# A change to a kernel

A Trainium2 kernel in raw Bass. Each change is traced through the code before it is run; then its result is given, and at the end why.

## The inputs

From the reference program:

~~~python
D_MODEL = 1024
BATCH = 1
SEQ = 256
DEPTH = 2
D_MIX = D_MODEL
D_FF = 2816
NORM_EPS = 1e-6
CONV_W = 4
A_WIDTH = 384
A_HEADS = 6
A_HEAD_DIM = A_WIDTH // A_HEADS
LRU_C = 8.0
B_WIDTH = 384
B_HEADS = 6
B_HEAD_DIM = B_WIDTH // B_HEADS
B_GROUPS = 2
B_STATE = 128
B_CHUNK = 128
B_CONV_DIM = B_WIDTH + 2 * B_GROUPS * B_STATE
B_IN = B_WIDTH + B_CONV_DIM + B_HEADS
C_WIDTH = 256
C_GROUPS = 4
C_GROUP_DIM = C_WIDTH // C_GROUPS
C_CHUNK = 128
IN_COLS = 2 * A_WIDTH + B_IN + 2 * C_WIDTH
RET_HEADS = 4
RET_QK_DIM = 128
RET_V_DIM = 128
RET_CHUNK = 128
MLA_HEADS = 8
MLA_NOPE = 64
MLA_ROPE = 32
MLA_V = 64
Q_LORA = 256
KV_LORA = 128
Q_BLOCK = 128
ROPE_THETA = 10000.0
EPS = 1e-6
RET_Q_W = RET_HEADS * RET_QK_DIM
RET_V_W = RET_HEADS * RET_V_DIM
IN_SPLITS = [RET_Q_W, RET_Q_W, RET_V_W, RET_V_W, Q_LORA, KV_LORA, MLA_ROPE]
IN_WIDTH = sum(IN_SPLITS)
IN_OFFSETS = list(np.cumsum(IN_SPLITS)[:-1])
MIX_WIDTH = RET_HEADS * RET_V_DIM + MLA_HEADS * MLA_V
def setup_inputs(seed=0):
    out = dict(first_inputs(seed))
    for name, value in second_inputs(seed + 1).items():
        if name != "x":
            out[name + "_2"] = value
    return out
def setup_inputs(seed=0):
    import zlib
    import numpy as np
    out = dict(_drawn_inputs(seed))
    spreads = {}
    factors = {'lru_b_r': 8.0,
     'lru_b_i': 8.0,
     'sgu_ln_g': 3.407,
     'sgu_ln_b': 8.0,
     'ffn1_norm_2': 8.0,
     'mix_norm_2': 4.255,
     'ret_head_norm_2': 8.0,
     'q_lat_norm_2': 8.0,
     'kv_lat_norm_2': 8.0,
     'qn_nope_2': 8.0,
     'qn_rope_2': 8.0,
     'kn_nope_2': 8.0,
     'kn_rope_2': 8.0,
     'ffn2_norm_2': 8.0}
    for name, (base, spread) in spreads.items():
        noise = np.random.default_rng([zlib.crc32(name.encode()), seed]).standard_normal(out[name].shape)
        drawn = base * np.exp(spread * noise) if base else spread * noise
        out[name] = __import__('jax').numpy.asarray(drawn.astype(out[name].dtype))
    for name, factor in factors.items():
        out[name] = (out[name] * factor).astype(out[name].dtype)
    return out
~~~

## The kernel

This version passes the check below. Parts that the changes do not touch are left out, as marked.

~~~python
import numpy as np
import concourse.bass as bass
import concourse.mybir as mybir
from concourse.alu_op_type import AluOpType as ALU
F32 = mybir.dt.float32
F32R = mybir.dt.float32r
I32 = mybir.dt.int32
ACT = mybir.ActivationFunctionType
AX = mybir.AxisListType
P = 128
T = 256
D = 1024
# ... lines 13 to 25 left out
STAGES = [("ffn", 0), ("mix1", 0), ("ffn", 1), ("ffn", 2), ("mix1", 1), ("ffn", 3),
          ("ffn", 4), ("mix2", 0), ("ffn", 5), ("ffn", 6), ("mix2", 1), ("ffn", 7)]
FFN_STAGE = [e for e, (k, _) in enumerate(STAGES) if k == "ffn"]
AFTER = ["mix1", "post", "mix1", "post", "mix2", "plain", "mix2", "end"]
LAST = CHUNKS - 1
# ... lines 31 to 35 left out
ADD_SCALE = {7: 0.5, 8: 1.0, 9: 0.5, 10: 0.5, 11: 1.0, 12: 0.5}
# ... lines 37 to 43 left out
def down_unit(e, j, i):
    return FIRST_UNIT[e] + 6 * j + 4 + i + (4 if j < LAST else 0)
# ... lines 46 to 67 left out
def turned_at(m, e, t, n):
    lo, hi = pieces(e, t)[n]
    bank = m.tr[t] if lo == 2 else m.acc[t][lo // 4]
# ... lines 71 to 82 left out
    at, out = 0, {}
# ... lines 84 to 102 left out
        at, n = CONST[name]
# ... lines 104 to 124 left out
    def up(self):
        self.raised += 1
        return self.sem, 1
    def at(self, n):
        return self.sem, n
class Steps:
    def __init__(self, nc, name, table, first):
        self.sem, self.name, self.table, self.first, self.raised = (
            nc.alloc_semaphore(name), name, table, first, 0)
# ... lines 134 to 137 left out
    def at(self, step, turn):
        return self.sem, 1 if self.first else self.table[self.name, step, turn]
class Signals:
    def __init__(self, nc, table, first):
# ... lines 142 to 156 left out
        self.stored = nc.alloc_semaphore("out_stored")
# ... lines 158 to 168 left out
        self.last_low = [Signal(nc, f"last_hidden_low_{t}") for t in two]
        self.acc_done = [Signal(nc, f"acc_done_{t}") for t in two]
# ... lines 171 to 174 left out
        self.x_ready = [Signal(nc, f"x_ready_{t}") for t in two]
# ... lines 176 to 184 left out
        self.vec = Steps(nc, "mixer_vector", table, first)
# ... lines 186 to 191 left out
class Memory:
    def __init__(self, nc):
# ... lines 194 to 202 left out
        self.gpre = self.C("gpre").rearrange("p (e k) -> p e k", e=len(STAGES))
# ... lines 204 to 210 left out
        self.cols = 15856
        self.scratch = sb("scratch", [P, self.cols])
        self.place = 0
        bank = [nc.alloc_psum_tensor(f"ps_{n}", [P, 512], F32)
                for n in ("acc00", "acc01", "acc10", "acc11", "gu0", "gu1", "tr0", "tr1")]
        self.acc = [[bank[0], bank[1]], [bank[2], bank[3]]]
        self.gu, self.tr = bank[4:6], bank[6:8]
# ... lines 218 to 221 left out
        self.hh = self.fr[:, 0:1024].rearrange("p (t n) -> p t n", t=4)
        self.hl = self.fr[:, 1024:2048].rearrange("p (t n) -> p t n", t=4)
# ... lines 224 to 231 left out
    def carve(self, at, *shape):
        n = int(np.prod(shape))
        assert at + n <= self.cols, (at, shape)
        a = self.scratch[:, at:at + n]
        self.place = at + n
# ... lines 237 to 241 left out
    def then(self, *shape):
        return self.carve(self.place, *shape)
    def C(self, name):
        at, n = CONST[name]
        return self.const[:, at:at + n]
    def p1(self, name):
        at, n = P1[name]
        return self.params[:, at:at + n]
    def p2(self, name):
        at, n = P2[name]
        return self.params[:, at:at + n]
class Mixer1:
    def __init__(self, m):
# ... lines 255 to 261 left out
        self.row = m.carve(m.place, D)
        self.conv = m.carve(m.place - D, 10, T)
# ... lines 264 to 272 left out
        self.sp = m.then(5, 15)
# ... lines 274 to 283 left out
class Mixer2:
    def __init__(self, m):
        self.gg = m.carve(0, 2, 512)
        self.turn = m.carve(0, 2, 512)
        at = m.place
# ... lines 289 to 295 left out
        q_at = m.place
        self.q, self.k = m.then(2, 768), m.then(2, 768)
        self.v = m.then(2, 512)
        qt_at = m.place
        self.row = m.carve(qt_at, D)
        self.q_t = m.carve(qt_at, 8, T)
        kt_at = m.place
        self.k_t = m.then(8, T)
        end = m.place
# ... lines 305 to 307 left out
        self.small = m.carve(m.cols - 240, 240)
        def cut(at, n):
            return self.small[:, at:at + n]
        assert end <= m.cols - 240, end
# ... lines 312 to 321 left out
        self.kr = m.carve(m.cols - 240 + 174, 2, 32)
        self.cT_h = m.fr[:, 0:768].rearrange("p (k t) -> p k t", k=3)
        self.cT_l = m.fr[:, 768:1536].rearrange("p (k t) -> p k t", k=3)
def tok(t):
    return slice(t * P, (t + 1) * P)
# ... lines 327 to 330 left out
def hidden_place(j, t):
    return 2 * (j % 2) + t
def both_places(j):
    return slice(2 * (j % 2), 2 * (j % 2) + 2)
# ... lines 335 to 343 left out
def load_first(engine, m, aps, k, half, landed):
    cols = slice(512 * k + 256 * half, 512 * k + 256 * half + 256)
    engine.dma_start(m.unit(0)[:, cols], aps["stream"][0, :, cols]).then_inc(landed, 16)
def tensor_program(nc, m, s, m1, m2):
    pe = nc.tensor
    ident = m.C("ident")
    def split_weights(u, lo, n):
        slot = u % RING
        return m.wh[:, slot, lo:lo + n], m.wl[:, slot, lo:lo + n]
    def product(out, xh, xl, weights, start, stop):
        wh, wl = weights
        pe.matmul(out, xh, wh, start=start, stop=False)
        pe.matmul(out, xh, wl, start=False, stop=False)
        return pe.matmul(out, xl, wh, start=False, stop=stop)
# ... lines 358 to 360 left out
    def turn_x(e, t, n):
        kind = STAGES[e][0]
        lo, hi = pieces(e, t)[n]
        if kind != "ffn":
            pe.wait_ge(*s.xn_ready[t].at(normed_count(e, t, n)))
        elif e:
            pe.wait_ge(*s.x_ready[t].at(2 * (e - 1) + lo // 4 + 1))
# ... lines 368 to 370 left out
        for k in range(lo, hi):
            p = pe.transpose(turned_at(m, e, t, n)[:, (k - lo) * P:(k - lo + 1) * P], source[:, t, k * P:(k + 1) * P], ident)
        p.then_inc(*s.x_turned[t].up())
    def gate_up(f, j, t, q):
        e = FFN_STAGE[f]
# ... lines 376 to 382 left out
        for kk in range(2):
            k = 2 * q + kk
            p = product(m.gu[t][:, :], m.xh[:, k, tok(t)], m.xl[:, k, tok(t)],
                        split_weights(u, 512 * kk, 512), k == 0, k == KD - 1)
# ... lines 387 to 392 left out
    def turn_last(f, t):
        pe.wait_ge(*s.hid_done[t].at(11 * f + LAST + 1))
        for i in range(2):
            p = pe.transpose(m.tr[t][:, i * P:(i + 1) * P], m.hid[:, t, i * P:(i + 1) * P], ident)
        p.then_inc(*s.turned[t].up())
    def down(f, j, t, half):
        place = hidden_place(j, t)
        if j < LAST:
            pe.wait_ge(*s.both_low.at(squared_count(f, j)))
        else:
            pe.wait_ge(*s.last_low[t].at(f + 1))
        for i in range(2):
            u = down_unit(FFN_STAGE[f], j, i)
            if half == 0 and (t == 0 or j in (0, LAST)):
                pe.wait_ge(*s.low_done.at(u + 1))
            p = product(m.acc[t][half][:, :], m.hh[:, place, tok(i)], m.hl[:, place, tok(i)],
                        split_weights(u, 512 * half, 512), j == 0 and i == 0, j == LAST and i == 1)
            if j == LAST and i == 1:
                p.then_inc(*s.acc_done[t].up())
# ... lines 412 to 417 stand in the diff
            pe.wait_ge(*s.x_split[t].at(piece_count(e, t, piece_of(e, t, q))))
        pe.wait_ge(*s.low_done.at(u + 1))
        for kk in range(2):
            k = 2 * q + kk
            p = product(out[:, 0:width], m.xh[:, k, tok(t)], m.xl[:, k, tok(t)],
                        split_weights(u, kk * width, width), k == 0, k == KD - 1)
        if q == 3:
            p.then_inc(*s.pe.done(*step))
            if t == 1:
                s.freed[u] = s.pe.at(*step)
        elif t == 1:
            release(p, u, s.unit_free)
    def out_part(e, t, u, n, xh, xl):
        if t == 0:
            pe.wait_ge(*s.low_done.at(u + 1))
        for half in range(2):
            p = product(m.acc[t][half][:, :], xh, xl, split_weights(u, 512 * half, 512), n == 0,
                        n == KD - 1)
            if n == KD - 1:
                p.then_inc(*s.acc_done[t].up())
                s.freed[u] = s.acc_done[t].at(s.acc_done[t].raised)
        if t == 1 and n < KD - 1:
            release(p, u, s.unit_free)
    def wake(n):
        pe.wait_ge(*s.setup.at(1))
        one = m.minus_half[:, 0:1]
        pe.matmul(m.tr[1][:, 0:n], one.broadcast_to([P, P]), one.broadcast_to([P, n]), start=True, stop=True)
    used = []
    def kind(t, k, of_x, of_weights):
        return pe.matmul(m.gu[t][:, :], of_x[:, k, tok(t)], of_weights[:, k // 2, 512 * (k % 2):512 * (k % 2) + 512],
# ... lines 448 to 500 left out
    def units(f, j, t, lo, hi):
        for q in range(lo, hi):
            gate_up(f, j, t, q)
    def steady(f):
        for j in range(1, LAST):
            for t in range(2):
                units(f, j, t, 0, 4)
            for t in range(2):
                down(f, j - 1, t, 0)
                down(f, j - 1, t, 1)
    def last_of_first(f):
        units(f, LAST, 0, 0, 4)
        units(f, LAST, 1, 0, 1)
        down(f, LAST - 1, 0, 0)
        turn_last(f, 0)
        down(f, LAST - 1, 0, 1)
        down(f, LAST, 0, 0)
        down(f, LAST, 0, 1)
        units(f, LAST, 1, 1, 4)
    def post(f, e):
        last_of_first(f)
        down(f, LAST - 1, 1, 0)
        down(f, LAST - 1, 1, 1)
# ... lines 524 to 527 left out
        down(f, LAST, 1, 0)
        down(f, LAST, 1, 1)
# ... lines 530 to 534 left out
    def plain(f, e):
        last_of_first(f)
        down(f, LAST - 1, 1, 0)
        turn_last(f, 1)
        down(f, LAST - 1, 1, 1)
        turn_x(e, 0, 0)
        turn_x(e, 0, 1)
        down(f, LAST, 1, 0)
        down(f, LAST, 1, 1)
        units(f + 1, 0, 0, 0, 2)
        turn_x(e, 1, 0)
        turn_x(e, 1, 1)
        units(f + 1, 0, 0, 2, 4)
        units(f + 1, 0, 1, 0, 4)
    def end(f, e):
        last_of_first(f)
        down(f, LAST - 1, 1, 0)
# ... lines 552 to 558 stand in the diff
        vu, tiles, out = zdt + 4, zdt + 8, zdt + 21
        done, A, V, G = s.pe.done, s.act, s.vec, s.pool
        conv = m1.conv
        def tile(n, out):
            u = tiles + n
            pe.wait_ge(*s.low_done.at(u + 1))
            wh, wl = split_weights(u, 0, 1024)
            for k in range(KD):
                w = slice(k * P, (k + 1) * P)
                pe.matmul(out, wh[:, w], m.xh[:, k, :], start=k == 0, stop=False)
                pe.matmul(out, wh[:, w], m.xl[:, k, :], start=False, stop=False)
                p = pe.matmul(out, wl[:, w], m.xh[:, k, :], start=False, stop=k == KD - 1)
            p.then_inc(*done(f"tile{n}", l))
# ... lines 572 to 576 left out
        def spatial():
# ... lines 578 to 582 left out
            out = m.tr[0].rearrange("p (t n) -> p t n", t=2)
# ... lines 584 to 587 left out
        def turn_spatial():
            for t in range(2):
                pe.wait_ge(*V.at(f"sg{t}", l))
            for j in range(2):
                for t in range(2):
                    p = pe.transpose(m.tr[1][:, j * T + t * P:j * T + (t + 1) * P], m1.sg[:, t, j * P:(j + 1) * P],
# ... lines 594 to 618 left out
        def chunk_scores():
            pe.wait_ge(*A.at("silu bc", l))
            pe.wait_ge(*V.at("sg low", l))
            for g in range(2):
                for c in range(2):
                    pe.matmul(m.tr[0][:, (2 * g + c) * P:(2 * g + c + 1) * P], conv[:, 3 + g, tok(c)],
                              conv[:, 5 + g, tok(c)], start=True, stop=True)
            for g in range(2):
                p = pe.transpose(m.tr[1][:, tok(g)], conv[:, 3 + g, 0:P], ident)
            p.then_inc(*done("cb", l))
        def turn_inputs(t):
            pe.wait_ge(*A.at("silu x", l))
            turn_three(lambda j: conv[:, 7 + j, tok(t)], m.gu[t], f"x turned{t}")
        def chunk_state():
            pe.wait_ge(*G.at("xdec", l))
            pe.wait_ge(*A.at("b_tok", l))
            for g in range(2):
                p = pe.matmul(m.tr[1][:, 192 * g:192 * g + 192], m1.b_tok[:, tok(g)],
                              m1.xdec[:, 192 * g:192 * g + 192], start=True, stop=True)
            p.then_inc(*done("state", l))
        def chunk_outputs(t):
# ... lines 640 to 642 left out
            for h in range(6):
                p = pe.matmul(m.gu[t][:, 64 * h:64 * h + 64], m1.diff[:, h, tok(t)],
                              m1.xdt[:, t, 64 * h:64 * h + 64], start=True, stop=True)
            p.then_inc(*done(f"y{t}", l))
        def from_state():
            pe.wait_ge(*A.at("state", l))
            pe.wait_ge(*V.at("cb", l))
            for g in range(2):
                p = pe.matmul(m.tr[0][:, 192 * g:192 * g + 192], conv[:, 5 + g, P:T],
                              m1.state[:, 192 * g:192 * g + 192], start=True, stop=True)
            p.then_inc(*done("y_off", l))
        def turn_normed(t):
            pe.wait_ge(*V.at(f"yn{t}", l))
            turn_three(lambda j: m1.y[:, t, j * P:(j + 1) * P], (m.tr[1], m.gu[0])[t], f"yn turned{t}")
        def zdt_part(t, q):
            part(e, t, zdt, q, ZDT_W, m.gu[t], True, (f"zdt{t}", l))
        def vu_part(t, q):
            part(e, t, vu, q, 512, m.tr[t], False, (f"vu{t}", l))
# ... lines 661 to 666 left out
        def output(t, n):
# ... lines 668 to 675 left out
            if k < 3:
                out_part(e, t, out + n, n, m.xh[:, k, tok(t)], m.xl[:, k, tok(t)])
            else:
                out_part(e, t, out + n, n, m1.mix_h[:, k - 3, tok(t)], m1.mix_l[:, k - 3, tok(t)])
        pe.wait_ge(s.const_loaded, 16)
        last_of_first(f)
        down(f, LAST - 1, 1, 0)
        down(f, LAST - 1, 1, 1)
# ... lines 684 to 687 left out
        down(f, LAST, 1, 0)
        down(f, LAST, 1, 1)
# ... lines 690 to 756 left out
    def mix2(f, e):
# ... lines 758 to 779 left out
        def turn_latent(t):
            pe.wait_ge(*V.at(f"lat{t}", turn))
            for j in range(3):
                p = pe.transpose(m.tr[t][:, j * P:(j + 1) * P], m2.lat[:, t, j * P:(j + 1) * P], ident)
            p.then_inc(*done(f"lat turned{t}", turn))
        def up_queries(t, i):
# ... lines 786 to 791 left out
            xh, xl = m2.cT_h[:, i, tok(t)], m2.cT_l[:, i, tok(t)]
            product(m.acc[0][0][:, :], xh, xl, split_weights(uq + i, 0, 512), i == 0, i == 1)
            p = product(m.acc[0][1][:, 0:256], xh, xl, split_weights(uq + i, 512, 256), i == 0, i == 1)
# ... lines 795 to 800 left out
        def up_keys(t):
# ... lines 802 to 805 left out
            xh, xl = m2.cT_h[:, 2, tok(t)], m2.cT_l[:, 2, tok(t)]
            product(m.acc[1][0][:, :], xh, xl, split_weights(uq + 2, 0, 512), True, True)
            p = product(m.acc[1][1][:, :], xh, xl, split_weights(uq + 2, 512, 512), True, True)
# ... lines 809 to 1026 left out
def scalar_program(nc, m, s, m1, m2, aps):
# ... lines 1028 to 1030 left out
    def split(n):
        for _ in range(n):
            u = at_unit[0]
            if u == UNITS:
                return
            act.wait_ge(*s.loaded(u))
            if u >= RING:
                act.wait_ge(*s.freed[u - RING])
            if gains[u]:
                e, k = gains[u]
                go(m.wh[:, u % RING, 0:512], m.unit(u)[:, 0:512], ACT.Copy, scale=m.gpre[:, e, k:k + 1])
                a = go(m.wh[:, u % RING, 512:1024], m.unit(u)[:, 512:1024], ACT.Copy,
                       scale=m.gpre[:, e, k + 1:k + 2])
            else:
                a = go(m.wh[:, u % RING, 0:widths[u]], m.unit(u)[:, 0:widths[u]], ACT.Copy)
            a.then_inc(*s.high_done.up())
            at_unit[0] += 1
# ... lines 1048 to 1051 left out
    def post_squares(e, t, half):
        scale = 1 / 16 if HALF_STEP[e] else 1 / 32
        act.wait_ge(*s.acc_done[t].at(2 * (e - 1) + half + 1))
        go(m.mg[:, t, 512 * half:512 * half + 512], m.acc[t][half][:, :], ACT.Square, scale=scale,
           accum_out=m.pss[:, t, half:half + 1]).then_inc(*s.post_squared[t].up())
    def x_squares(e, t, half):
        if e:
            act.wait_ge(*s.x_ready[t].at(2 * (e - 1) + half + 1))
# ... lines 1060 to 1062 left out
        go(m.mg[:, t, 512 * half:512 * half + 512], m.x[:, t, 512 * half:512 * half + 512], ACT.Square,
           scale=1 / 32, accum_out=m.xss[:, t, half:half + 1]).then_inc(*s.x_squared[t].up())
    def x_high(e, t, n):
        lo, hi = pieces(e, t)[n]
        act.wait_ge(*s.x_turned[t].at(piece_count(e, t, n)))
        go(m.xh[:, lo:hi, tok(t)], by_head(turned_at(m, e, t, n), hi - lo), ACT.Copy).then_inc(
            *s.x_high[t].up())
    def silu(f, j, t):
        act.wait_ge(*s.gu_done[t].at(11 * f + j + 1))
        if j == 0:
            act.wait_ge(*s.x_rms[t].at(FFN_STAGE[f] + 1))
        go(m.s[:, t, :], m.gu[t][:, 0:CW], ACT.Silu, scale=m.xr[:, t:t + 1]).then_inc(*s.silu_done[t].up())
    def last_high(f, t):
        act.wait_ge(*s.turned[t].at(f + 1))
        go(m.hh[:, hidden_place(LAST, t), :], m.tr[t][:, 0:CW], ACT.Copy).then_inc(*s.last_high[t].up())
    def both_high(f, j):
        act.wait_ge(*s.squared.at(squared_count(f, j)))
        go(m.hh[:, both_places(j), :], m.hid_t, ACT.Copy).then_inc(*s.both_high.up())
    def load_gain(e):
        if e:
            act.wait_ge(*s.x_ready[1].at(2 * e))
        act.dma_start(m.gpost[:, :], aps["post_gains"][e]).then_inc(s.post_gain_loaded, 16)
    def load_params(e):
        kind, l = STAGES[e]
        name, n = ("params1", P1_COLS) if kind == "mix1" else ("params2", P2_COLS)
        act.dma_start(m.params[:, 0:n], aps[name][l]).then_inc(s.params_loaded, 16)
    def load_row(e):
        mixer = m1 if STAGES[e][0] == "mix1" else m2
        act.dma_start(mixer.row, aps["gain_rows"][mixer_turn(e)]).then_inc(s.row_loaded, 16)
# ... lines 1092 to 1116 left out
    def steady(f):
        e = FFN_STAGE[f]
# ... lines 1119 to 1203 left out
    def mix1(f, e):
# ... lines 1205 to 1209 left out
        def gelu_vu(t):
            act.wait_ge(*E.at(f"vu{t}", l))
            go(m1.vu[:, t, :], m.tr[t][:, :], ACT.Gelu_apprx_tanh).then_inc(*done(f"vu{t}", l))
# ... lines 1213 to 1220 left out
        def softplus_exp():
            for step in ("dt0", "dt1", "sp lambda"):
                act.wait_ge(*V.at(step, l))
            go(m1.sp[:, 1, :], m1.sp[:, 0, :], ACT.Abs).then_inc(*done("sp abs", l))
            act.wait_ge(*s.act.at("sp abs", l))
            go(m1.sp[:, 1, :], m1.sp[:, 1, :], ACT.Exp, scale=-1.0).then_inc(*done("sp exp", l))
            go(m1.neg_a, m.p1("a_log"), ACT.Exp).then_inc(*done("neg_a", l))
        def softplus_ln():
            act.wait_ge(*V.at("sp one", l))
            go(m1.sp[:, 3, :], m1.sp[:, 2, :], ACT.Ln).then_inc(*done("sp ln", l))
# ... lines 1231 to 1234 left out
        def decay_steps(g):
            act.wait_ge(*V.at("cs", l))
            act.wait_ge(*E.at("heads", l))
            for h in range(2 * g, 2 * g + 2):
                bank = (m.acc[0][0], m.acc[0][1], m.acc[1][0])[h // 2]
                for c in range(2):
                    at = T * (h % 2) + P * c
                    a = go(m1.diff[:, h, tok(c)], bank[:, at:at + P], ACT.Relu, scale=-1.0,
# ... lines 1243 to 1248 left out
        def sg_high():
            act.wait_ge(*E.at("sg turned", l))
            go(m1.mix_h[:, 3:5, :], by_head(m.tr[1][:, :], 2), ACT.Copy).then_inc(*done("sg high", l))
# ... lines 1252 to 1280 left out
        def yn_high(t):
            act.wait_ge(*E.at(f"yn turned{t}", l))
            go(m1.mix_h[:, 0:3, tok(t)], by_head((m.tr[1], m.gu[0])[t][:, 0:384], 3),
# ... lines 1284 to 1292 left out
        def b_out():
            act.wait_ge(*E.at("cb", l))
            go(m1.b_tok, m.tr[1][:, 0:T], ACT.Copy).then_inc(*done("b_tok", l))
        def state_out():
            act.wait_ge(*E.at("state", l))
            go(m1.state, m.tr[1][:, 0:384], ACT.Copy).then_inc(*done("state", l))
# ... lines 1299 to 1305 left out
        split(1)
        silu(f, LAST, 0)
        last_high(f, 0)
        split(1)
        post_squares(e, 0, 0)
        post_squares(e, 0, 1)
        split(1)
        x_squares(e, 0, 0)
        x_squares(e, 0, 1)
        silu(f, LAST, 1)
        split(1)
        last_high(f, 1)
        split(1)
# ... lines 1319 to 1326 stand in the diff
        split(1)
        x_squares(e, 1, 0)
        x_squares(e, 1, 1)
        x_high(e, 1, 0)
        silu_z(0)
        table(GELU)
        x_high(e, 1, 1)
        split(1)
        split(1)
        split(1)
        split(1)
        gelu_vu(0)
        table(SILU)
# ... lines 1340 to 1422 left out
    def mix2(f, e):
# ... lines 1424 to 1431 left out
        def latent_high(t):
            act.wait_ge(*E.at(f"lat turned{t}", turn))
            for i in range(3):
                a = go(m2.cT_h[:, i, tok(t)], m.tr[t][:, i * P:(i + 1) * P], ACT.Copy,
# ... lines 1436 to 1455 left out
        def heads_out(t, banks, out, scale, wait, step):
            act.wait_ge(*E.at(wait, turn))
            for i in range(2):
                src = banks[i][0:96, :].rearrange("p (h t) -> p h t", h=4)
                a = go(out[0:96, 4 * i:4 * i + 4, tok(t)], src, ACT.Copy, **scale)
            a.then_inc(*done(step, turn))
        def queries_out(t):
            act.wait_ge(*V.at("gqk", turn))
            heads_out(t, m.acc[0] if t else m.tr, m2.q_t, {"scale": m2.gqk[0:96, 0:1]}, f"q turned{t}",
                      f"qT{t}")
        def keys_out(t):
            heads_out(t, m.acc[1] if t else m.tr, m2.k_t, {}, f"k turned{t}", f"kT{t}")
# ... lines 1468 to 1474 left out
        def weights_out(t, part):
            act.wait_ge(*E.at(f"p turned{t}{part}", turn))
            n = 4 // (t + 1)
            for i, bank in enumerate(m.tr):
# ... lines 1479 to 1481 left out
        def rotary_turned(t, which):
            name = ("rk", "rq")[which]
            act.wait_ge(*E.at(f"{name} turned{t}", turn))
            go((m2.rk_t, m2.rq_t)[which][:, :, tok(t)], by_head((m.acc[0] if t else m.tr)[which][:, :], 4),
# ... lines 1486 to 1493 left out
        def attended_high(t):
            act.wait_ge(*E.at(f"o turned{t}", turn))
            act.wait_ge(*E.at(f"rg{t}", turn))
            go(m.xh[:, 4:8, tok(t)], by_head((m.gu[0] if t else m.acc[1][0])[:, :], 4), ACT.Copy).then_inc(
                *done(f"o high{t}", turn))
        def retained_high(t):
            act.wait_ge(*E.at(f"y turned{t}", turn))
            act.wait_ge(*E.at(f"rg{t}", turn))
            go(m.xh[:, 0:4, tok(t)], by_head((m.gu[1] if t else m.acc[1][1])[:, :], 4), ACT.Copy).then_inc(
# ... lines 1503 to 1613 left out
    act.dma_start(m.const[:, 0:FIRST_CONST], aps["const"][:, 0:FIRST_CONST]).then_inc(s.first_const_loaded, 16)
    load_first(act, m, aps, 0, 0, s.first_landed)
    load_first(act, m, aps, 1, 0, s.loaded(0)[0])
# ... lines 1617 to 1619 left out
    for f, e in enumerate(FFN_STAGE):
        steady(f)
        {"mix1": mix1, "mix2": mix2, "post": post, "plain": plain, "end": end}[AFTER[f]](f, e + 1)
        assert f == LAST_FFN or at_unit[0] == FIRST_UNIT[FFN_STAGE[f + 1]] + 10, (f, at_unit[0])
def vector_program(nc, m, s, m1, m2):
    vec = nc.vector
    tt, ts, stt = vec.tensor_tensor, vec.tensor_scalar, vec.scalar_tensor_tensor
    widths, gains = unit_widths(), unit_gains()
    at_unit = [0]
    def split(n):
        for _ in range(n):
            u = at_unit[0]
            if u == UNITS:
                return
            w = widths[u]
            vec.wait_ge(*s.high_done.at(u))
            if gains[u]:
                e, k = gains[u]
                stt(m.wl[:, u % RING, 0:512], m.unit(u)[:, 0:512], m.gpre[:, e, k:k + 1],
                    m.wh[:, u % RING, 0:512].bitcast(F32), ALU.mult, ALU.subtract)
                v = stt(m.wl[:, u % RING, 512:1024], m.unit(u)[:, 512:1024], m.gpre[:, e, k + 1:k + 2],
                        m.wh[:, u % RING, 512:1024].bitcast(F32), ALU.mult, ALU.subtract)
            else:
                v = tt(m.wl[:, u % RING, 0:w], m.unit(u)[:, 0:w], m.wh[:, u % RING, 0:w].bitcast(F32),
                       ALU.subtract)
            v.then_inc(*s.low_done.up())
            at_unit[0] += 1
    def post_scale(e, t, half):
        vec.wait_ge(s.post_gain_loaded, 16 * e)
        vec.wait_ge(*s.post_squared[t].at(2 * (e - 1) + half + 1))
        cols = slice(512 * half, 512 * half + 512)
        tt(m.mg[:, t, cols], m.acc[t][half][:, :], m.gpost[:, cols], ALU.mult).then_inc(
            *s.post_scaled[t].up())
    def post_mean(e, t):
        vec.wait_ge(*s.post_squared[t].at(2 * e))
        ts(m.pm[:, t:t + 1], m.pss[:, t, 0:1], m.pss[:, t, 1:2], EPS * (4 if HALF_STEP[e] else 1), ALU.add,
           ALU.add).then_inc(*s.post_mean[t].up())
    def post_add(e, t, half):
        vec.wait_ge(*s.post_rms[t].at(e))
        vec.wait_ge(*s.post_scaled[t].at(2 * (e - 1) + half + 1))
        cols = slice(512 * half, 512 * half + 512)
        stt(m.x[:, t, cols], m.mg[:, t, cols], m.pr[:, t:t + 1], m.x[:, t, cols], ALU.mult,
            ALU.add).then_inc(*s.x_ready[t].up())
    def update(e, t, half):
        cols = slice(512 * half, 512 * half + 512)
# ... lines 1665 to 1670 stand in the diff
            *s.x_mean[t].up())
    def normed(e, t, n):
        lo, hi = pieces(e, t)[n]
        vec.wait_ge(*s.x_rms[t].at(e + 1))
        vec.wait_ge(s.row_loaded, 16 * (mixer_turn(e) + 1))
        row = (m1 if STAGES[e][0] == "mix1" else m2).row
        cols = slice(lo * P, hi * P)
        stt(m.mg[:, t, cols], m.x[:, t, cols], m.xr[:, t:t + 1], row[:, cols], ALU.mult, ALU.mult).then_inc(
            *s.xn_ready[t].up())
    def x_low(e, t, n):
        lo, hi = pieces(e, t)[n]
        vec.wait_ge(*s.x_high[t].at(piece_count(e, t, n)))
        tt(m.xl[:, lo:hi, tok(t)], by_head(turned_at(m, e, t, n), hi - lo),
           m.xh[:, lo:hi, tok(t)].bitcast(F32), ALU.subtract).then_inc(*s.x_split[t].up())
    def hidden(f, j, t):
        vec.wait_ge(*s.silu_done[t].at(11 * f + j + 1))
        stt(m.hid[:, t, :], m.gu[t][:, CW:2 * CW], m.xr[:, t:t + 1], m.s[:, t, :], ALU.mult,
# ... lines 1688 to 1695 left out
    def both_low(f, j):
        vec.wait_ge(*s.both_high.at(squared_count(f, j)))
        places = both_places(j)
        tt(m.hl[:, places, :], m.hid_t, m.hh[:, places, :].bitcast(F32), ALU.subtract).then_inc(*s.both_low.up())
    def last_low(f, t):
        vec.wait_ge(*s.last_high[t].at(f + 1))
        place = hidden_place(LAST, t)
        tt(m.hl[:, place, :], m.tr[t][:, 0:CW], m.hh[:, place, :].bitcast(F32), ALU.subtract).then_inc(
            *s.last_low[t].up())
# ... lines 1705 to 1707 left out
    def first_low():
        for k in range(2):
            at = slice(512 * k, 512 * k + 512)
            vec.wait_ge(*s.first_high[k].at(1))
            v = stt(m.wl[:, 0, at], m.unit(0)[:, at], m.gpre[:, 0, k:k + 1], m.wh[:, 0, at].bitcast(F32), ALU.mult,
# ... lines 1713 to 1751 left out
    def post(f, e):
# ... lines 1753 to 1756 left out
        last_low(f, 0)
# ... lines 1758 to 1766 left out
        last_low(f, 1)
# ... lines 1768 to 1784 left out
    def plain(f, e):
# ... lines 1786 to 1789 left out
        last_low(f, 0)
        split(1)
        update(e, 0, 0)
        update(e, 0, 1)
        split(1)
        hidden(f, LAST, 1)
        last_low(f, 1)
# ... lines 1797 to 1801 left out
        update(e, 1, 0)
        update(e, 1, 1)
# ... lines 1804 to 1806 left out
        x_mean(e, 1)
        x_low(e, 1, 1)
        hidden(f + 1, 0, 0)
        split(2)
        hidden(f + 1, 0, 1)
    def end(f, e):
        split(1)
        both_low(f, LAST - 1)
        split(1)
        hidden(f, LAST, 0)
        last_low(f, 0)
        update(e, 0, 0)
        update(e, 0, 1)
# ... lines 1820 to 1826 stand in the diff
        own = s.vec.at
        sp = [m1.sp[:, i, :] for i in range(5)]
        def dt(t):
            vec.wait_ge(*A.at(f"z{t}", l))
            tt(sp[0][:, 6 * t:6 * t + 6], m.gu[t][:, 384:390], m.p1("dt_bias"), ALU.add).then_inc(
                *done(f"dt{t}", l))
        def conv(n):
            taps, _, j, c = conv_params(n)
            vec.wait_ge(*A.at(f"conv{n}", l))
            for i in range(3):
                if i:
                    vec.wait_ge(*own(f"tap{n} {i - 1}", l))
                back = 3 - i
                v = stt(m1.conv[:, n, back:T], m.gu[(n + 3) % 2][:, 0:T - back],
                        m.p1(taps)[:, i * c + j:i * c + j + 1], m1.conv[:, n, back:T], ALU.mult, ALU.add)
                v.then_inc(*done(f"tap{n} {i}" if i < 2 else f"conv{n}", l))
        def softplus_in():
            ts(sp[0][:, 12:15], m.p1("lambda"), -1.0, None, ALU.mult).then_inc(*done("sp lambda", l))
        def softplus_one():
            vec.wait_ge(*A.at("sp exp", l))
            ts(sp[2], sp[1], 1.0, None, ALU.add).then_inc(*done("sp one", l))
            vec.wait_ge(*own("sp one", l))
            stt(sp[1], sp[2], -1.0, sp[1], ALU.add, ALU.subtract).then_inc(*done("sp lost", l))
        def softplus_sum():
            vec.wait_ge(*A.at("sp ln", l))
            vec.reciprocal(sp[2], sp[2]).then_inc(*done("sp inverse", l))
            vec.wait_ge(*own("sp inverse", l))
            tt(sp[1], sp[1], sp[2], ALU.mult).then_inc(*done("sp part", l))
            vec.wait_ge(*own("sp part", l))
            tt(sp[3], sp[3], sp[1], ALU.subtract).then_inc(*done("sp log", l))
            vec.wait_ge(*own("sp log", l))
            stt(sp[4], sp[0], 0.0, sp[3], ALU.max, ALU.add).then_inc(*done("sp", l))
            vec.wait_ge(*own("sp", l))
            vec.wait_ge(*A.at("neg_a", l))
            stt(m1.ad.rearrange("p (c h) -> p c h", c=2), sp[4][:, 0:12].rearrange("p (c h) -> p c h", c=2),
                -1.0, each(m1.neg_a, 2), ALU.mult, ALU.mult).then_inc(*done("ad", l))
            ts(m1.slope[:, 0, :], sp[4][:, 12:15], -8.0, None, ALU.mult)
            ts(m1.slope[:, 1, :], sp[4][:, 12:15], 8.0, None, ALU.mult).then_inc(*done("slope", l))
# ... lines 1865 to 1867 left out
        def lru_scale():
            vec.wait_ge(*A.at("a squared", l))
            stt(m1.r, m1.r, 1.0, m1.q, ALU.add, ALU.mult).then_inc(*done("one less a", l))
            vec.wait_ge(*own("one less a", l))
            ts(m1.r, m1.r, LN_MIN, None, ALU.max).then_inc(*done("lru scale", l))
        def lru_scan():
            vec.wait_ge(*G.at("lru input", l))
            for j in range(3):
                v = vec.tensor_tensor_scan(m1.r[:, j, :], m1.a[:, j, :], m1.i[:, j, :], 0.0, ALU.mult,
                                           ALU.add)
# ... lines 1878 to 1882 left out
        def masked_scores():
            vec.wait_ge(*E.at("cb", l))
            tt(m1.cb.rearrange("p g (c l) -> p (g c) l", c=2), by_head(m.tr[0][:, :], 4),
               each(m.C("upper"), 4), ALU.mult).then_inc(*done("cb", l))
        def x_steps(t):
            vec.wait_ge(*E.at(f"x turned{t}", l))
            x = by_head(m.gu[t][:, 0:384], 6)
            tt(by_head(m1.xdt[:, t, :], 6), x, spread(sp[4][:, 6 * t:6 * t + 6], 64), ALU.mult).then_inc(
# ... lines 1891 to 1896 left out
        def y_from_state():
# ... lines 1898 to 1900 left out
            tt(by_head(m1.xdec, 6), by_head(m.tr[0][:, 0:384], 6), spread(m1.ecs, 64),
# ... lines 1902 to 1904 left out
            tt(m1.xd[:, 1, :], m1.xd[:, 1, :], m1.xdec, ALU.add).then_inc(*done("xd sum", l))
        def y_out(t):
            vec.wait_ge(*own("xd sum" if t else "xd0", l))
            vec.wait_ge(*E.at(f"y{t}", l))
            tt(m1.y[:, t, :], m.gu[t][:, 0:384], m1.xd[:, t, :], ALU.add).then_inc(*done(f"y{t}", l))
        def y_mean(t):
            vec.wait_ge(*A.at(f"y squared{t}", l))
            ts(m1.yss[:, t, 1:2], m1.yss[:, t, 0:1], 1 / 384, EPS, ALU.mult, ALU.add).then_inc(
                *done(f"y mean{t}", l))
        def y_norm(t):
            vec.wait_ge(*G.at(f"y rms{t}", l))
            stt(m1.y[:, t, :], m1.y[:, t, :], m1.yss[:, t, 2:3], m.p1("ssd_norm"), ALU.mult,
                ALU.mult).then_inc(*done(f"yn{t}", l))
        def yn_low(t):
            vec.wait_ge(*A.at(f"yn high{t}", l))
            tt(m1.mix_l[:, 0:3, tok(t)], by_head((m.tr[1], m.gu[0])[t][:, 0:384], 3),
               m1.mix_h[:, 0:3, tok(t)].bitcast(F32), ALU.subtract).then_inc(*done(f"yn low{t}", l))
        def v_stats(t):
# ... lines 1923 to 1927 left out
            ts(m1.rstd[:, t, 0:1], m1.mv[:, t, 1:2], EPS, None, ALU.add).then_inc(*done(f"var{t}", l))
# ... lines 1929 to 1932 left out
        def gated(t):
            vec.wait_ge(*E.at("mixed", l))
            for g in range(4):
                c = slice(64 * g, 64 * g + 64)
                v = stt(m1.sg[:, t, c], m.tr[0][:, T * t + 64 * g:T * t + 64 * g + 64], m.p1("b_s")[:, g:g + 1],
                        m1.vu[:, t, 256 + 64 * g:256 + 64 * g + 64], ALU.add, ALU.mult)
            v.then_inc(*done(f"sg{t}", l))
        def sg_low():
            vec.wait_ge(*A.at("sg high", l))
            tt(m1.mix_l[:, 3:5, :], by_head(m.tr[1][:, :], 2), m1.mix_h[:, 3:5, :].bitcast(F32),
# ... lines 1943 to 1949 left out
        last_low(f, 0)
# ... lines 1951 to 1964 left out
        last_low(f, 1)
# ... lines 1966 to 2068 left out
    def mix2(f, e):
# ... lines 2070 to 2072 left out
        def latent_means(t):
            vec.wait_ge(*A.at(f"lat squared{t}", turn))
            ts(m2.lss[:, t, 0:1], m2.lss[:, t, 0:1], 1 / 256, EPS, ALU.mult, ALU.add)
            ts(m2.lss[:, t, 1:2], m2.lss[:, t, 1:2], 1 / 128, EPS, ALU.mult, ALU.add).then_inc(
# ... lines 2077 to 2089 left out
        def head_means(t):
# ... lines 2091 to 2094 left out
            vec.tensor_reduce(ss[:, 16:24], by_head(m2.q[:, t, 512:768], 8), AX.X, ALU.add).then_inc(
# ... lines 2096 to 2098 left out
            ts(ss[:, 16:25], ss[:, 16:25], 1 / 32, EPS, ALU.mult, ALU.add).then_inc(
# ... lines 2100 to 2113 left out
        def query_rope(t):
# ... lines 2115 to 2124 left out
            tt(q[:, :, 64:96], q[:, :, 64:96], turned, ALU.add).then_inc(*done(f"q{t}", turn))
        def key_rope(t):
# ... lines 2127 to 2134 left out
            tt(kr, a, b, ALU.add).then_inc(*done(f"kr{t}", turn))
# ... lines 2136 to 2146 left out
        def largest(t, part):
            n = (t + 1) * P
            lo, hi = (4 * part, 4 * part + 4) if t else (0, 8)
            vec.wait_ge(*own(f"scores{t}{part}", turn))
            vec.tensor_reduce(m2.mx[:, t, lo:hi], m2.s[t][:, lo:hi, 0:n], AX.X, ALU.max).then_inc(
                *done(f"top{t}{part}", turn))
            vec.wait_ge(*own(f"top{t}{part}", turn))
            ts(m2.mx[:, t, lo:hi], m2.mx[:, t, lo:hi], -1.0, None, ALU.mult).then_inc(
# ... lines 2155 to 2176 left out
        def retained_means(t):
            vec.wait_ge(*A.at(f"y squared{t}", turn))
            vec.tensor_reduce(m2.rss[:, t, :], by_head(m2.y[:, t, :], 4), AX.X, ALU.add).then_inc(
                *done(f"y sums{t}", turn))
            vec.wait_ge(*own(f"y sums{t}", turn))
            ts(m2.rss[:, t, :], m2.rss[:, t, :], 1 / 128, EPS, ALU.mult, ALU.add).then_inc(
# ... lines 2183 to 2288 left out
        update(e + 1, 1, 0)
        update(e + 1, 1, 1)
# ... lines 2291 to 2302 left out
    for f, e in enumerate(FFN_STAGE):
        steady(f)
        {"mix1": mix1, "mix2": mix2, "post": post, "plain": plain, "end": end}[AFTER[f]](f, e + 1)
def gpsimd_program(nc, m, s, m1, m2, aps):
# ... lines 2307 to 2317 left out
    def angles():
# ... lines 2319 to 2334 left out
        for i, quarter in ((0, 0.25), (1, 0.0)):
# ... lines 2336 to 2340 left out
            ts(turns, red, 1.0 / two_pi, quarter, ALU.mult, ALU.add).then_inc(*step.up())
            next_step()
            ts(turns, turns, magic, None, ALU.add).then_inc(*step.up())
            next_step()
            ts(turns, turns, -magic, None, ALU.add).then_inc(*step.up())
            for p in (part1, part2, part3):
# ... lines 2347 to 2349 left out
                tt(red, red, part, ALU.add).then_inc(*step.up())
            next_step()
            ts(red, red, quarter * two_pi, None, ALU.add).then_inc(*step.up())
# ... lines 2353 to 2370 left out
    def mix1(f, e):
# ... lines 2372 to 2376 left out
        def v_gain(t):
# ... lines 2378 to 2383 left out
            tt(v, v, m.p1("ln_b"), ALU.add).then_inc(*done(f"vn{t}", l))
# ... lines 2385 to 2404 left out
        def decayed_scores():
            pool.wait_ge(*V.at("cb", l))
            pool.wait_ge(*A.at("decays", l))
            for g in range(2):
                hs = slice(3 * g, 3 * g + 3)
# ... lines 2410 to 2437 left out
    def mix2(f, e):
# ... lines 2439 to 2441 left out
        def gained(t, i, source, gain, first):
            for a in range(2):
                c = slice(16 * a, 16 * a + 16)
                g = slice(16 * (a ^ (not first)), 16 * (a ^ (not first)) + 16)
# ... lines 2446 to 2457 left out
        def rope(t, which):
# ... lines 2459 to 2470 left out
            tt(m2.rkq[:, t, which, :], m2.turn[:, 0, :], m2.turn[:, 1, :], ALU.add).then_inc(
# ... lines 2472 to 2502 left out
    pool.dma_start(m.pos_i[:, :], aps["positions"]).then_inc(s.positions_loaded, 16)
    pool.wait_ge(*s.setup.at(1))
    begin()
    for f, e in enumerate(FFN_STAGE):
        {"mix1": mix1, "mix2": mix2, "post": post, "plain": plain, "end": end}[AFTER[f]](f, e + 1)
def sync_program(nc, m, s, aps):
    sp = nc.sync
    widths = unit_widths()
    def load(u):
        w = widths[u]
        sp.dma_start(m.unit(u)[:, 0:w], aps["stream"][u, :, 0:w]).then_inc(s.loaded(u)[0], 16)
    def load_x(t, n):
        cols = slice(P * pieces(0, t)[n][0], P * pieces(0, t)[n][1])
        sp.dma_start(m.x[:, t, cols], aps["x"][:, t, cols]).then_inc(s.x_loaded[t][n], 16)
    def load_second(k):
        cols = slice(512 * k, 512 * k + 512)
        sp.dma_start(m.unit(1)[:, cols], aps["stream"][1, :, cols]).then_inc(s.loaded(1)[0], 16)
    load_x(0, 0)
    load_first(sp, m, aps, 0, 1, s.first_landed)
    load_first(sp, m, aps, 1, 1, s.loaded(0)[0])
    load_x(1, 0)
    load_x(0, 1)
    load_x(1, 1)
    load_second(0)
    load_second(1)
    load_x(0, 2)
    load_x(1, 2)
    for u in range(2, UNITS):
        if u == EARLY + RAW:
            rest = slice(FIRST_CONST, CONST_COLS)
            sp.dma_start(m.const[:, rest], aps["const"][:, rest]).then_inc(s.const_loaded, 16)
        if u >= EARLY + RAW:
# ... lines 2535 to 2546 stand in the diff
    m1, m2 = Mixer1(m), Mixer2(m)
    tensor_program(nc, m, s, m1, m2)
    scalar_program(nc, m, s, m1, m2, aps)
    vector_program(nc, m, s, m1, m2)
    gpsimd_program(nc, m, s, m1, m2, aps)
    sync_program(nc, m, s, aps)
def unit_of(w):
    return w.reshape(8, P, P).transpose(1, 0, 2).reshape(P, 8 * P)
def pairs_of(w):
    n = w.shape[1]
    return w.reshape(4, 2, P, n).transpose(0, 2, 1, 3).reshape(4, P, 2 * n)
def weight_stream(a):
    out = np.zeros((UNITS, P, 1024), np.float32)
    at = [0]
# ... lines 2561 to 2564 left out
    def ffn(w_gate, w_up, w_down):
        first = at[0]
        for j in range(CHUNKS):
            c = slice(j * CW, (j + 1) * CW)
            at[0] = first + gate_up_unit(0, j, 0)
            put(*pairs_of(np.concatenate([w_gate[:, c], w_up[:, c]], 1)))
            at[0] = first + down_unit(0, j, 0)
            put(w_down[j * CW:j * CW + P], w_down[j * CW + P:(j + 1) * CW])
        at[0] = first + FFN_UNITS
# ... lines 2574 to 2602 left out
    for l in range(LAYERS):
        for n in (1, 2):
            ffn(*(a[f"ffn{n}_w_{part}_2"][l] for part in ("gate", "up", "down")))
# ... lines 2606 to 2611 left out
def pre_gains(a):
    out = np.zeros((P, len(STAGES), KD), np.float32)
# ... lines 2614 to 2625 left out
def params1(a):
    out = np.zeros((LAYERS, P, P1_COLS), np.float32)
    for l in range(LAYERS):
# ... lines 2629 to 2645 left out
        for name, w in (("w_r", a["lru_w_r"][l]), ("w_i", a["lru_w_i"][l])):
            blocks = np.zeros((P, 3, P), np.float32)
            for h in range(6):
                c = slice(64 * (h % 2), 64 * (h % 2) + 64)
# ... lines 2650 to 2666 left out
SHAPES = {"x": (P, 2, D), "stream": (UNITS, P, 1024), "params1": (LAYERS, P, P1_COLS),
          "params2": (LAYERS, P, P2_COLS), "const": (P, CONST_COLS),
          "post_gains": (POSTS, P, D), "gain_rows": (2 * LAYERS, P, D)}
def declare(nc):
    aps = {n: nc.dram_tensor(n, s, F32, kind="ExternalInput").ap() for n, s in SHAPES.items()}
    aps["positions"] = nc.dram_tensor("positions", (P, 2), I32, kind="ExternalInput").ap()
    aps["out"] = nc.dram_tensor("out", (P, 2, D), F32, kind="ExternalOutput").ap()
    return aps
# ... lines 2675 to 2691 left out
~~~

## The check

Each version is built for the chip and then run in the instruction-level simulator with its race detector on. The run must end, and the outputs must be finite and agree with the reference within bounds. A version can fail by a data race, a semaphore race, a deadlock, NaN or inf, wrong values, a read of memory that it has not written, or a refusal by the build. The simulator fills memory that was never written with NaN and refuses most reads of bytes that still belong to an earlier tile. The race detector takes semaphore waits and drains, with what follows from them, as order. Queue order serves between TensorE's matmuls and transposes, except in the row-tile case below; on another engine it does not order a compute instruction's write after an earlier compute instruction's read, whatever the distance. It also counts as data races, when nothing orders them, two engines on one PSUM bank and 32-partition quadrant, reads included; two matmuls from different row tiles of one tiling mode into one bank and quadrant; and two Pool instructions in which different Q7 cores both read or both write the same 16 partitions, the cores being counted from each operand's start partition. A wait on an engine's compute instruction covers its earlier compute instructions. Most reads of SBUF or PSUM bytes last written under another tensor's name are refused, padding included.

## Change 1, to the kernel above

~~~diff
--- before.py
+++ after.py
@@ -412,6 +412,15 @@
                 s.freed[u] = s.acc_done[t].at(s.acc_done[t].raised)
             elif t == 1 and half == 1:
                 release(p, u, s.unit_free)
+    def last_down(f, piece):
+        place = hidden_place(LAST, 1)
+        pe.wait_ge(*s.last_low[1].at(f + 1))
+        cols = slice(256 * piece, 256 * piece + 256)
+        for i in range(2):
+            u = down_unit(FFN_STAGE[f], LAST, i)
+            p = product(m.acc[1][1][:, cols], m.hh[:, place, tok(i)], m.hl[:, place, tok(i)],
+                        split_weights(u, 512 + 256 * piece, 256), False, piece == 1 and i == 1)
+        p.then_inc(*s.acc_done[1].up())
     def part(e, t, u0, q, width, out, first, step=None):
         u = u0 + q
         if first and piece_of(e, t, q) is not None:
@@ -552,7 +561,8 @@
         turn_last(f, 1)
         down(f, LAST - 1, 1, 1)
         down(f, LAST, 1, 0)
-        down(f, LAST, 1, 1)
+        last_down(f, 0)
+        last_down(f, 1)
     def mix1(f, e):
         l = mixer_turn(e)
         zdt = FIRST_UNIT[e]
@@ -1319,8 +1329,8 @@
         x_high(e, 0, 0)
         x_high(e, 0, 1)
         x_high(e, 0, 2)
+        split(1)
         post_squares(e, 1, 0)
-        split(1)
         post_squares(e, 1, 1)
         split(1)
         split(1)
@@ -1665,6 +1675,11 @@
         vec.wait_ge(*s.acc_done[t].at(2 * (e - 1) + half + 1))
         stt(m.x[:, t, cols], m.acc[t][half][:, :], ADD_SCALE[e], m.x[:, t, cols], ALU.mult,
             ALU.add).then_inc(*s.x_ready[t].up())
+    def last_update(e, piece):
+        cols = slice(512 + 256 * piece, 512 + 256 * piece + 256)
+        vec.wait_ge(*s.acc_done[1].at(2 * (e - 1) + 2 + piece))
+        stt(m.x[:, 1, cols], m.acc[1][1][:, 256 * piece:256 * piece + 256], ADD_SCALE[e], m.x[:, 1, cols], ALU.mult,
+            ALU.add).then_inc(*s.x_ready[1].up())
     def x_mean(e, t):
         vec.wait_ge(*s.x_squared[t].at(2 * e + 2))
         ts(m.xm[:, t:t + 1], m.xss[:, t, 0:1], m.xss[:, t, 1:2], EPS, ALU.add, ALU.add).then_inc(
@@ -1820,7 +1835,8 @@
         hidden(f, LAST, 1)
         last_low(f, 1)
         update(e, 1, 0)
-        update(e, 1, 1)
+        last_update(e, 0)
+        last_update(e, 1)
     def mix1(f, e):
         l = mixer_turn(e)
         done, A, E, G = s.vec.done, s.act, s.pe, s.pool
@@ -2535,12 +2551,11 @@
             sp.wait_ge(*s.low_done.at(u - RAW + 1))
         load(u)
     n = 0
-    for t in range(2):
-        for half in range(2):
-            cols = slice(512 * half, 512 * half + 512)
-            sp.wait_ge(*s.x_ready[t].at(2 * (len(STAGES) - 1) + half + 1))
-            sp.dma_start(aps["out"][:, t, cols], m.x[:, t, cols]).then_inc(s.stored, 16)
-            n += 16
+    before = 2 * (len(STAGES) - 1)
+    for t, lo, hi, ready in ((0, 0, 512, 1), (0, 512, 1024, 2), (1, 0, 512, 1), (1, 512, 768, 2), (1, 768, 1024, 3)):
+        sp.wait_ge(*s.x_ready[t].at(before + ready))
+        sp.dma_start(aps["out"][:, t, lo:hi], m.x[:, t, lo:hi]).then_inc(s.stored, 16)
+        n += 16
     sp.wait_ge(s.stored, n)
 def build(nc, aps, table, first):
     m, s = Memory(nc), Signals(nc, table, first)
~~~

### Trace

1. The hunks in order.
 - Tensor: `last_down(f, piece)` is added. It writes `m.acc[1][1]` (PSUM bank acc11) at columns 0:256 or 256:512, reads `m.hh`, `m.hl` and the weight slots, and raises `acc_done[1]` once per call.
 - Tensor `end`: `down(f, LAST, 1, 1)` becomes `last_down(f, 0)` then `last_down(f, 1)`.
 - Scalar, the mix1 region: one `split(1)` moves ahead of `post_squares(e, 1, 0)`.
 - Vector: `last_update(e, piece)` is added. It reads acc11 in 256-column pieces, updates `m.x[:, 1, ...]` and raises `x_ready[1]`.
 - Vector `end`: `update(e, 1, 1)` becomes two `last_update` calls.
 - Sync: the output stores go from four to five, with new `x_ready` values.

2. Indices of `last_down`. Piece 0 uses `cols` 0:256 and weights from `512 + 0`, width 256. Piece 1 uses `cols` 256:512 and weights from 768, width 256. The old call used `split_weights(u, 512, 512)` into `m.acc[1][1][:, :]`. The two pieces cover the same output columns with the matching weight columns. The place is `hidden_place(LAST, 1)` and the inner index is `tok(i)`, as in `down`. The shapes agree: 128 by 128 stationary, 256 moving.

3. Accumulate flags. The old call had `j == 0 and i == 0` for start, which is False at `LAST`. `last_down` passes False, so nothing clears the bits of acc11. Both pieces add onto the sums left by chunks 0 to LAST-1. Stop is True only at piece 1, i 1. Is piece 0 readable without its own stop? The Trainium skill's PSUM page says `last_mm` behaves as 0x0, and that a synchronised read of a partial sum in mid-group is allowed. The values are complete for piece 0 after its six matmuls.

4. Operand readiness. `last_down` waits `s.last_low[1].at(f + 1)`, the same wait as `down` at `LAST`. It omits the `low_done` wait, but `down` takes it only for half 0, and `down(f, LAST, 0, 0)` and `down(f, LAST, 1, 0)` come earlier on the queue for the same two units. The weights are therefore ready.

5. Lost release. The old call ran `release(p, u, s.unit_free)` for `t == 1 and half == 1`. The units concerned are the down units of the final feed-forward stage. `split` asks `s.freed[u - RING]` only for a later u below `UNITS`, and returns at `UNITS`. The final stage's last down units have no successor a ring later, so no wait is left without its increment.

6. Count of `acc_done[1]`. In `end`, e is 12. Eleven earlier stages give 22. `down(f, LAST, 1, 0)` makes 23, `last_down(f, 0)` makes 24, `last_down(f, 1)` makes 25. `update(e, 1, 0)` waits 2*11+0+1 = 23. `last_update(e, 0)` waits 2*11+2+0 = 24, and `last_update(e, 1)` waits 25. Every wait can be met, and each covers the columns it reads.

7. Bank use between the engines. After count 24 the vector engine may start `stt(m.x[:, 1, cols], m.acc[1][1][:, 0:256], ...)`. At that moment the tensor queue continues with `last_down(f, 1)`. Its only wait is `s.last_low[1].at(f + 1)`, already met for piece 0. Its six matmuls write `m.acc[1][1][:, 256:512]`. Is there anything that makes the vector read wait for 25, or the matmuls wait for the read? `last_update(e, 0)` has only the wait for 24. The tensor side has no wait on `x_ready[1]` at all here. So the read of columns 0:256 and the writes of columns 256:512 are unordered.

8. Do disjoint columns help? `bank[3]` is one `[P, 512]` F32 tensor, 2048 bytes per partition, exactly one bank. Both accesses span all 128 partitions, hence all four quadrants. The PSUM page states that a TensorE write and a VectorE read of one bank and quadrant collide even at disjoint columns, and must be guarded by bank rather than address. The check counts that pair as a data race. The old form had half 0 in acc10 and half 1 in acc11, so reading one half while the other was written touched different banks. The split within a half removes that protection.

9. Would the vector engine in fact be late enough? `update(e, 1, 0)` stands before `last_update(e, 0)` and waits for 23, raised by matmuls directly in front of the new ones. That gives timing, not order: no semaphore links its end to the end of `last_down(f, 1)`. Between two engines the detector takes only waits and drains, with what follows from them.

10. The scalar move. Now `split(1)` comes before `post_squares(e, 1, 0)`, whose wait is on `acc_done[1]`. Could the split's ring wait need something that post-square feeds? The printed tensor code runs `down(f, LAST, 1, 0)` and `down(f, LAST, 1, 1)` next to each other, neither waiting on `post_squared`. Lines 684 to 687 and 690 on are left out, so the exact freeing unit cannot be named. Nothing printed makes a cycle, and the vector split follows `high_done` in the same unit order.

11. Stores. `before` is 22. For t 0 the waits are 23 and 24, each raised by `update`. For t 1 they are 23, 24 and 25, raised by `update(e, 1, 0)` and the two `last_update` calls. Column ranges 0:512, 512:768 and 768:1024 match the written pieces. n reaches 80 and five stores give 80. The store of 512:768 and the vector write of 768:1024 touch disjoint SBUF bytes, so no race lies there.

12. Weighing. Counts, values and stores hold together. The fault on every schedule is the missing order in step 7: a vector read of acc11 beside tensor writes to the same bank and quadrants. A deadlock from the moved split is only a remote possibility. The forecast is a data race, reported as a PSUM bank conflict between `last_update(e, 0)` and `last_down(f, 1)`.

Verdict before the run: it fails with a data race (chance of passing: 4 in 100).

### Result

The version failed with a data race.

~~~text
PsumBankConflict: PSUM bank conflict (core 0): DVE READ(ps_acc11) and the earlier PE WRITE(ps_acc11) both use PSUM bank 3, partitions 0-31, and nothing orders them: the earlier instruction is PE instruction #8759 and engine DVE is only synchronized with PE instructions through #8755.
Prior Instruction I-10518 :  PE Matmult out=[dt.float32@ps_acc11_set+256:[[512, 128], [1, 256]]] in=[dt.float32r@sb_wh_set+7936:[[8192, 128], [1, 256]], dt.float32r@sb_fr_set+384:[[2560, 128], [1, 128]]] start_tensor_calc=False stop_tensor_calc=False tile_size=(128, 128) tile_position=(0, 0) 
Current Instruction I-18830 : DVE TensorScalarPtr wait:S[acc_done_1]>=24 out=[dt.float32@sb_x_set+1536:[[2048, 128], [1, 256]]] in=[dt.float32@ps_acc11_set:[[512, 128], [1, 256]], 0.5, dt.float32@sb_x_set+1536:[[2048, 128], [1, 256]]] op0=AluOpType.mult reverse0=False op1=AluOpType.add reverse1=False apply_transpose=False is_tensor_scalar_addr=False is_scalar_tensor_tensor=True is_tensor_tensor_scan=False negate_second_output=False  update:S[x_ready_1]++1
~~~

## Trying a fix

Steps 7 and 8 found this. The prior PE Matmult at ps_acc11_set+256 is in last_down(f, 1); the DVE read waiting for acc_done_1 >= 24 is last_update(e, 0). DVE is ordered only through #8755, before #8759. Piece 1 needs a separate bank to keep the overlap.

~~~diff
--- before.py
+++ after.py
@@ -416,9 +416,9 @@
         place = hidden_place(LAST, 1)
         pe.wait_ge(*s.last_low[1].at(f + 1))
-        cols = slice(256 * piece, 256 * piece + 256)
+        out = (m.acc[1][1], m.tr[0])[piece][:, 0:256]
         for i in range(2):
             u = down_unit(FFN_STAGE[f], LAST, i)
-            p = product(m.acc[1][1][:, cols], m.hh[:, place, tok(i)], m.hl[:, place, tok(i)],
-                        split_weights(u, 512 + 256 * piece, 256), False, piece == 1 and i == 1)
+            p = product(out, m.hh[:, place, tok(i)], m.hl[:, place, tok(i)],
+                        split_weights(u, 512 + 256 * piece, 256), piece == 1 and i == 0, i == 1)
         p.then_inc(*s.acc_done[1].up())
     def part(e, t, u0, q, width, out, first, step=None):
@@ -1677,7 +1677,10 @@
             ALU.add).then_inc(*s.x_ready[t].up())
     def last_update(e, piece):
-        cols = slice(512 + 256 * piece, 512 + 256 * piece + 256)
+        cols = slice(512 + 256 * piece, 1024)
+        source = (m.acc[1][1][:, :], m.tr[0][:, 0:256])[piece]
         vec.wait_ge(*s.acc_done[1].at(2 * (e - 1) + 2 + piece))
-        stt(m.x[:, 1, cols], m.acc[1][1][:, 256 * piece:256 * piece + 256], ADD_SCALE[e], m.x[:, 1, cols], ALU.mult,
+        if piece:
+            vec.wait_ge(*s.x_ready[1].at(2 * (e - 1) + 2))
+        stt(m.x[:, 1, cols], source, ADD_SCALE[e], m.x[:, 1, cols], ALU.mult,
             ALU.add).then_inc(*s.x_ready[1].up())
     def x_mean(e, t):
~~~

After 24 nothing writes acc11, so DVE adds its finished left half and the right half's earlier sums. Piece 1 starts afresh in tr0, whose readers finished before last_low[0], already awaited by PE. DVE waits for x_ready[1] at 24 before adding tr0 to columns 768:1024; the counts stay 24 and 25. The remaining risks are a simulator objection to reading acc11's right columns without a stop of their own, and a tr0 use in left-out lines; both seem small. Chance of passing: 88 in 100.

The patched version passed the check.

The run confirms the separate bank, the read of acc11's right columns without a stop of their own, piece 0's last matmul having one in that bank, and the counts 24 and 25; no chip ran the patched version. The patch cures the fault: `last_update(e, 0)` can still overlap piece 1's matmuls. It gives up the even split of the vector work, since columns 768:1024 are now updated twice, the second update waiting for the first. The moved `split(1)` was not tested alone. No other printed place needs mending.

## Why change 1 failed

The deciding rule is on the Trainium skill's PSUM page: two engines conflict on one bank and quadrant even at disjoint columns. Before the change, the vector read of a finished half in acc10 met matmuls only into acc11, and acc11 was read only after its last write.

A run on a chip can go wrong: the page reports an error and wrong data when such accesses overlap. Whether they overlap here is not run.

The trace in hindsight. The forecast of the trace was right, and steps 7 and 8 decided it. The counts 23, 24, 25 and n = 80 recount correctly. Step 10's doubt about the moved `split(1)` rested on left-out lines. The patched version keeps that move and passes, so in the simulator it causes no deadlock. Step 5 was wrong to give the lost `release` to both down units: it stands under an `elif`, so at `LAST` the old call ran it only for i 0, and for i 1 it set `s.freed[u]` from `acc_done[1]`, an entry that `down(f, LAST, 1, 0)` still sets at its own count. Step 5 also relied on the unprinted body of `release` and value of `RING`. The patched version omits that release too and passes. It also keeps the missing `low_done` wait of step 4 and the five stores of step 11.

To carry over. When an accumulation is cut into column pieces so that another engine can start on the first, check that the later pieces do not write the same PSUM bank and quadrants while the first is read; a count that covers the columns read does not cover the bank.
